# A change to a kernel

A Trainium2 kernel in raw Bass. Each change is traced through the code before it is run; then its result is given, and at the end why.

## The inputs

From the reference program:

~~~python
D_MODEL = 1024
BATCH = 1
SEQ = 256
DEPTH = 2
N_EVEN = (DEPTH + 1) // 2
N_ODD = DEPTH // 2
DN_ALPHA = (2.0 * DEPTH) ** 0.25
DN_BETA = (8.0 * DEPTH) ** -0.25
LN_EPS = 1e-5
MIX_WIDTH_A = D_MODEL // 2
MIX_WIDTH_B = D_MODEL // 2
CHUNK = 128
GM_GROUPS = 4
GM_GROUP_DIM = MIX_WIDTH_A // GM_GROUPS
DA_HEADS = 4
DA_HEAD_DIM = MIX_WIDTH_B // DA_HEADS // 2
DA_V_DIM = 2 * DA_HEAD_DIM
Q_BLOCK = 128
EVEN_IN = 2 * MIX_WIDTH_A + 3 * MIX_WIDTH_B
RET_HEADS = 4
RET_QK_DIM = D_MODEL // RET_HEADS
RET_V_DIM = 2 * D_MODEL // RET_HEADS
RET_CHUNK = 128
ODD_IN = 2 * D_MODEL + 4 * D_MODEL
D_FF = 7 * D_MODEL // 2
N_EXPERTS = 8
TOP_K = 2
kernel_name = 'hybrid_gmlp_diffattn_retention_moe_deepnorm'
F32 = jnp.float32
~~~

The reference program's inputs, by name, type and shape:

~~~text
x: float32 [1, 256, 1024]
even_w_in: float32 [1, 1024, 2560]
even_w_s: float32 [1, 4, 128, 128]
even_b_s: float32 [1, 4, 128]
even_v_ln_g: float32 [1, 4, 128]
even_v_ln_b: float32 [1, 4, 128]
even_lam_q1: float32 [1, 64]
even_lam_k1: float32 [1, 64]
even_lam_q2: float32 [1, 64]
even_lam_k2: float32 [1, 64]
even_subln_g: float32 [1, 128]
even_w_o: float32 [1, 1024, 1024]
even_ln1_g: float32 [1, 1024]
even_ln1_b: float32 [1, 1024]
ffn_w1: float32 [1, 1024, 3584]
ffn_w3: float32 [1, 1024, 3584]
ffn_w2: float32 [1, 3584, 1024]
even_ln2_g: float32 [1, 1024]
even_ln2_b: float32 [1, 1024]
odd_w_in: float32 [1, 1024, 6144]
odd_gn_g: float32 [1, 4, 512]
odd_w_o: float32 [1, 2048, 1024]
odd_ln1_g: float32 [1, 1024]
odd_ln1_b: float32 [1, 1024]
router_w: float32 [1, 1024, 8]
router_b: float32 [1, 8]
moe_w1: float32 [1, 8, 1024, 3584]
moe_w3: float32 [1, 8, 1024, 3584]
moe_w2: float32 [1, 8, 3584, 1024]
odd_ln2_g: float32 [1, 1024]
odd_ln2_b: float32 [1, 1024]
~~~

## The kernel

This version passes the check below. Parts that the changes do not touch are left out, as marked.

~~~python
import math
from contextlib import ExitStack
import numpy as np
import concourse.bass as bass
from concourse import mybir
F32 = mybir.dt.float32
F32R = mybir.dt.float32r
I32 = mybir.dt.int32
ALU = mybir.AluOpType
ACT = mybir.ActivationFunctionType
AX_X = mybir.AxisListType.X
P = 128
SEQ = 256
T = SEQ // P
D = 1024
KB = D // P
DEPTH = 2
ALPHA = (2.0 * DEPTH) ** 0.25
EPS = 1e-5
COLS = 512
PIECE = 2048
FF = 7 * D // 2
STEPS = FF // COLS
FB = COLS // P
GROUPS = 4
HEADS = 4
DH = 64
LAM_INIT = 0.8 - 0.6 * math.exp(0.0)
RET_HEADS = 4
RET_V = 512
EXPERTS = 8
TILES = 2
ITEMS = TILES * EXPERTS
NOT_CHOSEN = 1000.0
LOWEST = -3.0e38
RAW_SLOTS = 6
SPLIT_SLOTS = 3
PIECES_PER_SWIGLU = 6 * STEPS
EVEN_IN = 0
EVEN_OUT = EVEN_IN + 10
FFN = EVEN_OUT + 4
ODD_IN = FFN + PIECES_PER_SWIGLU
ODD_OUT = ODD_IN + 24
MOE = ODD_OUT + 8
EVEN_ORDER = [2, 3, 4, 1, 0]
ODD_CHUNKS = 12
FFN_EVENTS = T * STEPS
TURN_X, TURN_MIX, TURN_X1, TURN_X2, TURN_O, TURN_X3 = 0, 4, 8, 12, 16, 24
TURN_BANKS = ([4, 5, 6, 7] + [2, 3, 6, 7] + [2, 3, 6, 7] + [0, 1, 2, 3]
              + [0, 1, 2, 3, 0, 1, 2, 3] + [2, 3, 5, 6])
C_IDENT, C_PRECEDES, C_ONES, C_SLOT, C_CAUSAL, C_REV = 0, 128, 256, 384, 512, 640
C_WIDTH = 648
SCORE_COLS = P + SEQ
VEC = dict(ln1=0, ln2=1, gn=2, oln1=3, oln2=4)
def constants():
    table = np.zeros((P, C_WIDTH), np.float32)
# ... lines 57 to 60 left out
    table[:, C_SLOT:C_SLOT + P] = i[None, :]
    table[:, C_CAUSAL:C_CAUSAL + P] = i[:, None] <= i[None, :]
    table[:, C_REV:C_REV + EXPERTS] = EXPERTS - np.arange(EXPERTS)[None, :]
    slopes = (2.0 ** (-8.0 * np.arange(1, HEADS + 1) / HEADS)).astype(np.float32)
    q = np.concatenate([np.repeat(i[:, None], P, 1), P + np.repeat(i[:, None], SEQ, 1)], 1)
    k = np.concatenate([np.arange(P), np.arange(SEQ)])[None, :]
    alibi = np.stack([np.where(q >= k, -s * (q - k).astype(np.float32), np.float32(-1e30)) for s in slopes], 1)
# ... lines 68 to 74 left out
def plus(base, n):
    return base + n if not (isinstance(base, int) and base == 0) else n
class Chain:
    def __init__(self, eng, sem):
        self.eng, self.sem, self.n = eng, sem, 0
    def link(self, ins):
        self.n += 1
        ins.then_inc(self.sem, 1)
        self.eng.wait_ge(self.sem, self.n)
def hybrid_trunk(nc, a, out):
    with ExitStack() as ctx:
        place = [16512]
        def sb(name, shape, dt=F32, at=None):
            size = 4 * int(np.prod(shape[1:]))
            if at is None:
                at = place[0]
                place[0] += (size + 31) // 32 * 32
            return nc.alloc_sbuf_tensor_at(name, shape, dt, offset=at)
# ... lines 93 to 96 left out
        def sem(name):
            return ctx.enter_context(nc.semaphore(name))
        psum = [ctx.enter_context(nc.psum_tensor(f"bank{i}", [P, COLS], F32)) for i in range(8)]
# ... lines 100 to 102 left out
        xt_at = region(2 * 16 * SEQ * 4)
# ... lines 104 to 106 left out
        table = sb("table", [P, C_WIDTH])
        vec = sb("vec", [P, 2048])
        bias = sb("bias", [P, HEADS, SCORE_COLS])
        ident = table[:, C_IDENT:C_IDENT + P]
# ... lines 111 to 136 left out
        spare = region(5120)
# ... lines 138 to 143 left out
        tok_hi = sb("tok_hi", [P, T, D], F32R, at=work + 16384)
        tok_lo = sb("tok_lo", [P, T, D], F32R, at=work + 24576)
        slot_hi = sb("slot_hi", [P, KB, P], F32R, at=work + 32768)
        slot_lo = sb("slot_lo", [P, KB, P], F32R, at=work + 36864)
        y_hi = sb("y_hi", [P, D], F32R, at=work + 40960)
        y_lo = sb("y_lo", [P, D], F32R, at=work + 45056)
        pick = sb("pick", [P, T, P], F32R, at=spare)
        pickT = sb("pickT", [P, SEQ], F32R, at=spare + 1024)
# ... lines 152 to 154 left out
        rb = sb("rb", [P, EXPERTS], at=spare + 2816)
        slot_no = sb("slot_no", [P, T, ITEMS], at=spare + 2848)
        gate = sb("gate", [P, T, ITEMS], at=spare + 2976)
        plan_f = sb("plan_f", [P, 6, 32], at=spare + 3104)
        plan = sb("plan", [P, 2, ITEMS], I32, at=spare + 3872)
        route = sb("route", [P, 10, T, EXPERTS], at=spare + 4000)
        assert place[0] <= nc.sbuf_usable_end
        def cols(first, n):
            return small[:, first:first + n]
# ... lines 164 to 175 left out
        piece_used = sem("piece_used")
# ... lines 177 to 194 left out
        silu_ready, g_ready, g_turned = sem("silu_ready"), sem("g_ready"), sem("g_turned")
        gT_hi_ready, gT_lo_ready = sem("gT_hi_ready"), sem("gT_lo_ready")
        tok_hi_ready, tok_lo_ready = sem("tok_hi_ready"), sem("tok_lo_ready")
        wr_hi_ready, wr_ready, logits_done = sem("wr_hi_ready"), sem("wr_ready"), sem("logits_done")
        gap_ready, odds_ready = sem("gap_ready"), sem("odds_ready")
        mask_ready, places_done, plan_ready = sem("mask_ready"), sem("places_done"), sem("plan_ready")
        pick_ready, gathered, pick_turned = sem("pick_ready"), sem("gathered"), sem("pick_turned")
        slot_hi_ready, slot_lo_ready, pickT_ready = sem("slot_hi_ready"), sem("slot_lo_ready"), sem("pickT_ready")
        y_hi_ready, y_lo_ready, scattered, added = sem("y_hi_ready"), sem("y_lo_ready"), sem("scattered"), sem("added")
        vector_step = sem("vector_step")
# ... lines 205 to 211 left out
        def _(sp):
# ... lines 213 to 217 left out
            def swiglu_stream(n, base, w1, w3, w2):
                def up(n, base, j):
                    for i, w in enumerate((w3, w1)):
                        for half in range(2):
                            load(n + 2 * i + half, base, col_piece(w, half, j * COLS), 4, COLS)
                def down(n, base, j):
                    for half in range(2):
                        load(n + half, base, row_piece(w2, j * 2 + half), 2, D)
                up(n, base, 0)
                with sp.Fori(1, STEPS) as j:
                    here = base + (j - 1) * 6
                    up(n + 4, here, j)
                    down(n + 8, here, j - 1)
                down(n + 4 + 6 * (STEPS - 1), base, STEPS - 1)
# ... lines 232 to 240 left out
            for pair in range(8):
                load(ODD_OUT + pair, 0, row_piece(a["odd_w_o"], pair), 2, D)
            sp.wait_ge(plan_ready, 1)
            with sp.Fori(0, TILES) as tile:
                with sp.Fori(0, EXPERTS) as e:
                    item = tile * EXPERTS + e
                    runs = sp.value_load(plan[0:1, 0, bass.ds(item, 1)], min_val=0, max_val=1)
                    before = sp.value_load(plan[0:1, 1, bass.ds(item, 1)], min_val=0, max_val=ITEMS - 1)
                    with sp.If(runs > 0):
                        w1, w3, w2 = (a[n][bass.ds(e, 1), :, :].rearrange("o k n -> (o k) n")
                                      for n in ("moe_w1", "moe_w3", "moe_w2"))
                        swiglu_stream(MOE, before * PIECES_PER_SWIGLU, w1, w3, w2)
            for t in range(T):
                sp.wait_ge(x_ready, 3 * T + t + 1)
                sp.dma_start(out[t * P:(t + 1) * P, :], x[:, t, :]).then_inc(stored, 16)
            sp.wait_ge(stored, 16 * T)
        @block.gpsimd
        def _(pool):
            for t in range(T):
                pool.dma_start(x[:, t, :], a["x"][t * P:(t + 1) * P, :]).then_inc(x_landed, 16)
            pool.dma_start(table[:], a["table"]).then_inc(table_landed, 16)
            pool.dma_start(bias[:], a["alibi"]).then_inc(bias_landed, 16)
            for i, n in enumerate(("even_lam_q1", "even_lam_k1", "even_lam_q2", "even_lam_k2")):
                pool.dma_start(lam_in[:, i, :], a[n].partition_broadcast(P)).then_inc(gating_landed, 16)
            pool.dma_start(v_gain[:], a["even_v_ln_g"].partition_broadcast(P)).then_inc(gating_landed, 16)
            pool.dma_start(v_bias[:], a["even_v_ln_b"].partition_broadcast(P)).then_inc(gating_landed, 16)
            pool.dma_start(gate_w[:], a["even_w_s_t"]).then_inc(gating_landed, 16)
            pool.dma_start(b_s[:], a["even_b_s_t"]).then_inc(gating_landed, 16)
            pool.dma_start(sub_gain[:], a["even_subln_g"].partition_broadcast(P)).then_inc(gating_landed, 16)
            def norm_vectors(at, names, width):
                for i, n in enumerate(names):
                    pool.dma_start(vec[:, i * width:(i + 1) * width],
                                   a[n].partition_broadcast(P)).then_inc(vec_landed[at], 16)
            norm_vectors(0, ("even_ln1_g", "even_ln1_b"), D)
            pool.wait_ge(bias_used, 1)
            pool.dma_start(bias[:], a["decay"]).then_inc(decay_landed, 16)
            pool.wait_ge(x_ready, T)
            norm_vectors(1, ("even_ln2_g", "even_ln2_b"), D)
            pool.wait_ge(x_ready, 2 * T)
            norm_vectors(2, ("odd_gn_g",), 2048)
            pool.wait_ge(o_ready, RET_HEADS)
            norm_vectors(3, ("odd_ln1_g", "odd_ln1_b"), D)
            pool.dma_start(wr[:], a["router_w"].rearrange("(k p) e -> p k e", p=P)).then_inc(router_landed, 16)
            pool.dma_start(rb[:], a["router_b"].partition_broadcast(P)).then_inc(router_landed, 16)
            pool.wait_ge(x_ready, 3 * T)
            norm_vectors(4, ("odd_ln2_g", "odd_ln2_b"), D)
        @block.tensor
        def _(pe):
            def split_product(acc, hi, lo, b_hi, b_lo, start, stop):
                pe.matmul(acc, hi, b_hi, start=start, stop=False)
                pe.matmul(acc, hi, b_lo, start=False, stop=False)
                return pe.matmul(acc, lo, b_hi, start=False, stop=stop)
            def col_product(n, base, half, banks, hi, lo):
                pe.wait_ge(lo_ready, plus(base, n + 1))
                s = n % SPLIT_SLOTS
                for k in range(4):
# ... lines 297 to 321 left out
            def turn_x(first_group, src=x):
                for i in range(4):
                    turn(first_group + i, src, 2 * i)
                pe.wait_ge(xt_lo_ready, first_group + 4)
            def linear(n, number, banks, hold=2):
                if number >= hold:
                    pe.wait_ge(lin_read, number - hold + 1)
                for half in range(2):
                    col_product(n + half, 0, half, banks, xt_hi, xt_lo)
            def swiglu(n, base, events, hi, lo, tiles, y_banks):
                h3, h1 = [0, 1][:tiles], [2, 3][:tiles] if tiles == 2 else [1]
                def up(n, base, done):
                    for half in range(2):
                        col_product(n + half, base, half, h3, hi, lo)
                    if done is not None:
                        pe.wait_ge(gT_lo_ready, done)
                    for half in range(2):
                        col_product(n + 2 + half, base, half, h1, hi, lo)
                def down(n, base, start, stop):
                    for half in range(2):
                        row_product(n + half, base, 2 * half, y_banks, gT_hi, gT_lo,
                                    start and half == 0, stop and half == 1)
                def turn_g(done):
                    for t in range(tiles):
                        pe.wait_ge(g_ready, plus(done, t + 1))
                        for b in range(FB):
                            last = pe.transpose(psum[h1[t]][:, b * P:(b + 1) * P], g[:, t, b * P:(b + 1) * P], ident)
                        last.then_inc(g_turned, 1)
                up(n, base, None)
                turn_g(events)
                up(n + 4, base, plus(events, tiles))
                down(n + 8, base, True, False)
                turn_g(plus(events, tiles))
                with pe.Fori(2, STEPS) as j:
                    here = base + (j - 1) * 6
                    now = events + j * tiles
                    up(n + 4, here, now)
                    down(n + 8, here, False, False)
                    turn_g(now)
                pe.wait_ge(gT_lo_ready, plus(events, STEPS * tiles))
                down(n + 4 + 6 * (STEPS - 1), base, False, True)
            pe.wait_ge(table_landed, 16)
            pe.wait_ge(x_landed, 16 * T)
# ... lines 365 to 504 left out
            for t in range(T):
                last = pe.matmul(psum[1][:, 2 * EXPERTS:3 * EXPERTS], ones, masks[:, t, :], start=(t == 0), stop=(t == 1))
            last.then_inc(places_done, 1)
            pe.wait_ge(plan_ready, 1)
            pe.wait_ge(tok_lo_ready, 1)
            with pe.Fori(0, TILES) as tile:
                with pe.Fori(0, EXPERTS) as e:
                    item = tile * EXPERTS + e
                    runs = pe.value_load(plan[0:1, 0, bass.ds(item, 1)], min_val=0, max_val=1)
                    before = pe.value_load(plan[0:1, 1, bass.ds(item, 1)], min_val=0, max_val=ITEMS - 1)
                    with pe.If(runs > 0):
                        pe.wait_ge(pick_ready, before + 1)
                        pe.wait_ge(added, before * 4)
                        for banks, tok in (((2, 3), tok_hi), ((6, 7), tok_lo)):
                            for k in range(KB):
                                for t in range(T):
                                    last = pe.matmul(psum[banks[k // 4]][:, (k % 4) * P:(k % 4 + 1) * P],
                                                     tok[:, t, k * P:(k + 1) * P], pick[:, t, :],
                                                     start=(t == 0), stop=(t == T - 1))
                        last.then_inc(gathered, 1)
                        for t in range(T):
                            last = pe.transpose(psum[1][:, t * P:(t + 1) * P], pick[:, t, :].bitcast(F32), ident)
                        last.then_inc(pick_turned, 1)
                        pe.wait_ge(slot_lo_ready, before + 1)
                        pe.wait_ge(pickT_ready, before + 1)
                        swiglu(MOE, before * PIECES_PER_SWIGLU, before * STEPS + FFN_EVENTS,
                               slot_hi, slot_lo, 1, [[4, 5]])
                        pe.wait_ge(y_lo_ready, before + 1)
                        for t in range(T):
                            for h in range(2):
                                bank = psum[(2, 3, 6, 7)[2 * t + h]]
                                c = slice(h * COLS, (h + 1) * COLS)
                                pe.matmul(bank[:], pickT[:, t * P:(t + 1) * P], y_hi[:, c], start=True, stop=False)
                                pe.matmul(bank[:], pickT[:, t * P:(t + 1) * P], y_lo[:, c],
                                          start=False, stop=True).then_inc(scattered, 1)
        @block.scalar
        def _(act):
            done = [0]
            def hi_part(n, base, landings):
                act.wait_ge(landed[n % RAW_SLOTS], plus(landings, 16 * (n // RAW_SLOTS + 1)))
                if not isinstance(base, int) or n >= SPLIT_SLOTS:
                    act.wait_ge(piece_used, plus(base, n + 1 - SPLIT_SLOTS))
                act.activation(w_hi[:, n % SPLIT_SLOTS, :], raw[:, n % RAW_SLOTS, :], ACT.Copy).then_inc(hi_ready, 1)
            def split_to(n):
                while done[0] < n:
                    hi_part(done[0], 0, 0)
                    done[0] += 1
            def turned_hi(group, blk, banks=None):
                act.wait_ge(turned, group + 1)
                act.activation(xt_hi[:, blk:blk + 2, :], psum[TURN_BANKS[group]][:].rearrange("p (k s) -> p k s", k=2),
                               ACT.Copy).then_inc(xt_hi_ready, 1)
            def read_linear(last_piece, banks, dst, fn=ACT.Copy):
                split_to(last_piece + 2)
                act.wait_ge(piece_used, last_piece + 1)
                for t in range(T):
                    last = act.activation(dst[t], psum[banks[t]][:], fn)
                last.then_inc(lin_read, 1)
            def root(number, dst, src):
                act.wait_ge(var_ready, number)
                act.activation(dst, src, ACT.Sqrt).then_inc(std_ready, 1)
            def swiglu(n, base, landings, events, tiles):
                h1 = [2, 3] if tiles == 2 else [1]
                def silu_step(n, base, now):
                    act.wait_ge(piece_used, plus(base, n + 1))
                    for t in range(tiles):
                        act.activation(silu[:, t, :], psum[h1[t]][:], ACT.Silu).then_inc(silu_ready, 1)
                def turned_g(now):
                    for t in range(tiles):
                        act.wait_ge(g_turned, plus(now, t + 1))
                        act.activation(gT_hi[:, :, t * P:(t + 1) * P], psum[h1[t]][:].rearrange("p (b s) -> p b s", b=FB),
                                       ACT.Copy).then_inc(gT_hi_ready, 1)
                for i in range(done[0] - n if tiles == 2 else 0, 6):
                    hi_part(n + i, base, landings)
                    if i == 5:
                        silu_step(n + 3, base, events)
                turned_g(events)
                with act.Fori(1, STEPS) as j:
                    here = base + (j - 1) * 6
                    land = landings + (j - 1) * 16
                    now = events + j * tiles
                    for i in range(2, 6):
                        hi_part(n + 4 + i, here, land)
                    silu_step(n + 7, here, now)
                    for i in range(6, 8):
                        hi_part(n + 4 + i, here, land)
                    turned_g(now)
# ... lines 591 to 633 left out
            root(3, std[:, 0:T], var_eps[:, 0:T])
            for i in range(4):
                turned_hi(TURN_X1 + i, 2 * i)
            swiglu(FFN, 0, 0, 0, T)
            done[0] = ODD_IN
            split_to(ODD_IN + 2)
            root(4, std[:, 0:T], var_eps[:, 0:T])
# ... lines 641 to 668 left out
            act.wait_ge(router_landed, 32)
            act.activation(wr_hi[:], wr[:], ACT.Copy).then_inc(wr_hi_ready, 1)
            for i in range(4):
                turned_hi(TURN_X3 + i, 2 * i)
            act.wait_ge(gap_ready, 1)
            act.activation(odds, gap, ACT.Exp).then_inc(odds_ready, 1)
            act.wait_ge(plan_ready, 1)
            with act.Fori(0, TILES) as tile:
                with act.Fori(0, EXPERTS) as e:
                    item = tile * EXPERTS + e
                    runs = act.value_load(plan[0:1, 0, bass.ds(item, 1)], min_val=0, max_val=1)
                    before = act.value_load(plan[0:1, 1, bass.ds(item, 1)], min_val=0, max_val=ITEMS - 1)
                    with act.If(runs > 0):
                        act.wait_ge(gathered, before + 1)
                        for i in range(2):
                            last = act.activation(slot_hi[:, 4 * i:4 * i + 4, :],
                                                  psum[2 + i][:].rearrange("p (k s) -> p k s", k=4), ACT.Copy)
                        last.then_inc(slot_hi_ready, 1)
                        act.wait_ge(pick_turned, before + 1)
                        act.activation(pickT[:], psum[1][:, 0:SEQ], ACT.Copy).then_inc(pickT_ready, 1)
                        pieces = before * PIECES_PER_SWIGLU
                        swiglu(MOE, pieces, before * (16 * STEPS), before * STEPS + FFN_EVENTS, 1)
                        act.wait_ge(piece_used, pieces + (MOE + PIECES_PER_SWIGLU))
                        for h in range(2):
                            act.activation(y_hi[:, h * COLS:(h + 1) * COLS], psum[4 + h][:],
                                           ACT.Copy).then_inc(y_hi_ready, 1)
            root(10, std[:, 0:T], var_eps[:, 0:T])
        @block.vector
        def _(dve):
            own = Chain(dve, vector_step)
            done = [0]
            def lo_part(n, base):
                dve.wait_ge(hi_ready, plus(base, n + 1))
                dve.tensor_tensor(w_lo[:, n % SPLIT_SLOTS, :], raw[:, n % RAW_SLOTS, :],
                                  w_hi[:, n % SPLIT_SLOTS, :].bitcast(F32), ALU.subtract).then_inc(lo_ready, 1)
            def split_to(n):
                while done[0] < n:
                    lo_part(done[0], 0)
                    done[0] += 1
# ... lines 708 to 716 left out
            def layer_norm(number, root_no, last_piece, banks):
                if banks:
                    split_to(last_piece + 1)
                    dve.wait_ge(piece_used, last_piece + 1)
                for t in range(T):
                    for h in range(2):
                        part = x[:, t, h * COLS:(h + 1) * COLS]
                        if banks:
                            ins = dve.scalar_tensor_tensor(out=part, in0=part, scalar=ALPHA, in1=psum[banks[t][h]][:],
                                                           op0=ALU.mult, op1=ALU.add)
                            if (t, h) == (1, 1):
                                own.link(ins)
                for t in range(T):
                    for h in range(2):
                        ins = dve.bn_stats(stats[:, 2 * t + h, :], x[:, t, h * COLS:(h + 1) * COLS])
                own.link(ins)
                for t in range(T):
                    ins = dve.bn_aggr(mean_var[:, t, :], stats[:, 2 * t:2 * t + 2, :])
                own.link(ins)
                own.link(dve.tensor_copy(var_eps[:, 0:T], mean_var[:, 0:T, 1]))
                inverse_root(root_no, rstd[:, 0:T], var_eps[:, 0:T], std[:, 0:T])
                dve.wait_ge(vec_landed[(0, 1, 3, 4)[number]], 32)
                for t in range(T):
                    own.link(dve.tensor_scalar(x[:, t, :], x[:, t, :], mean_var[:, t, 0:1], rstd[:, t:t + 1],
                                               ALU.subtract, ALU.mult))
                    own.link(dve.tensor_tensor(x[:, t, :], x[:, t, :], vec[:, 0:D], ALU.mult))
                    dve.tensor_tensor(x[:, t, :], x[:, t, :], vec[:, D:2 * D], ALU.add).then_inc(x_ready, 1)
            def swiglu(n, base, events, tiles):
                h3, h1 = [0, 1][:tiles], [2, 3] if tiles == 2 else [1]
                def product(now):
                    for t in range(tiles):
                        dve.wait_ge(silu_ready, plus(now, t + 1))
                        dve.tensor_tensor(g[:, t, :], silu[:, t, :], psum[h3[t]][:], ALU.mult).then_inc(g_ready, 1)
                def turned_g(now):
                    for t in range(tiles):
                        dve.wait_ge(gT_hi_ready, plus(now, t + 1))
                        dve.tensor_tensor(gT_lo[:, :, t * P:(t + 1) * P], psum[h1[t]][:].rearrange("p (b s) -> p b s", b=FB),
                                          gT_hi[:, :, t * P:(t + 1) * P].bitcast(F32), ALU.subtract).then_inc(gT_lo_ready, 1)
                for i in range(done[0] - n if tiles == 2 else 0, 6):
                    lo_part(n + i, base)
                product(events)
                turned_g(events)
                with dve.Fori(1, STEPS) as j:
                    here = base + (j - 1) * 6
                    now = events + j * tiles
                    for i in range(2, 6):
                        lo_part(n + 4 + i, here)
                    product(now)
                    for i in range(6, 8):
                        lo_part(n + 4 + i, here)
                    turned_g(now)
# ... lines 768 to 890 left out
            split_to(EVEN_OUT + 6)
            for i in range(4):
                turned_lo(TURN_X1 + i, 2 * i)
            swiglu(FFN, 0, 0, T)
            done[0] = ODD_IN
            layer_norm(1, 4, ODD_IN - 1, [[4, 5], [6, 7]])
            split_to(ODD_IN + 2)
# ... lines 898 to 1007 left out
                own.link(dve.tensor_tensor(plan_f[:, i + 1, 16:32], plan_f[:, i, 16:32],
                                           plan_f[:, i, 16 - 2 ** i:32 - 2 ** i], ALU.add))
            own.link(dve.tensor_tensor(plan_f[:, 5, 16:32], plan_f[:, 4, 16:32], plan_f[:, 0, 16:32], ALU.subtract))
            dve.tensor_copy(plan[:, 0, :], plan_f[:, 0, 16:32])
            own.link(dve.tensor_copy(plan[:, 1, :], plan_f[:, 5, 16:32]))
            dve.sem_inc(plan_ready, 1)
            with dve.Fori(0, TILES) as tile:
                with dve.Fori(0, EXPERTS) as e:
                    item = tile * EXPERTS + e
                    runs = dve.value_load(plan[0:1, 0, bass.ds(item, 1)], min_val=0, max_val=1)
                    before = dve.value_load(plan[0:1, 1, bass.ds(item, 1)], min_val=0, max_val=ITEMS - 1)
                    with dve.If(runs > 0):
                        dve.wait_ge(pick_turned, before)
                        for t in range(T):
                            ins = dve.tensor_scalar(pick[:, t, :], table[:, C_SLOT:C_SLOT + P],
                                                    slot_no[:, t, bass.ds(item, 1)], None, ALU.is_equal)
                        ins.then_inc(pick_ready, 1)
                        dve.wait_ge(slot_hi_ready, before + 1)
                        for i in range(2):
                            ins = dve.tensor_copy(slot_lo[:, 4 * i:4 * i + 4, :],
                                                  psum[6 + i][:].rearrange("p (k s) -> p k s", k=4))
                        ins.then_inc(slot_lo_ready, 1)
                        swiglu(MOE, before * PIECES_PER_SWIGLU, before * STEPS + FFN_EVENTS, 1)
                        for h in range(2):
                            c = slice(h * COLS, (h + 1) * COLS)
                            dve.wait_ge(y_hi_ready, before * 2 + (h + 1))
                            ins = dve.tensor_tensor(y_lo[:, c], psum[4 + h][:], y_hi[:, c].bitcast(F32), ALU.subtract)
                        ins.then_inc(y_lo_ready, 1)
                        for t in range(T):
                            for h in range(2):
                                part = x[:, t, h * COLS:(h + 1) * COLS]
                                dve.wait_ge(scattered, before * 4 + (2 * t + h + 1))
                                dve.wait_ge(added, before * 4)
                                dve.scalar_tensor_tensor(out=part, in0=psum[(2, 3, 6, 7)[2 * t + h]][:],
                                                         scalar=gate[:, t, bass.ds(item, 1)], in1=part,
                                                         op0=ALU.mult, op1=ALU.add).then_inc(added, 1)
            own.link(dve.memset(stats[:], 0.0))
            layer_norm(3, 10, None, None)
def kernel(**inputs):
# ... lines 1047 to 1052 left out
    table, alibi, decay = constants()
# ... lines 1054 to 1065 left out
    for name, value in arrays.items():
        value = _np.ascontiguousarray(value)
        feed[f"in_{name}"] = value
        aps[name] = nc.dram_tensor(f"in_{name}", value.shape, _mybir.dt.from_np(value.dtype), kind="ExternalInput").ap()
    out = nc.dram_tensor("out_x", (SEQ, D), F32, kind="ExternalOutput").ap()
# ... lines 1071 to 1074 left out
~~~

## The check

Each version is built for the chip and then run in the instruction-level simulator with its race detector on. The run must end, and the outputs must be finite and agree with the reference within bounds. A version can fail by a data race, a semaphore race, a deadlock, NaN or inf, wrong values, a read of memory that it has not written, or a refusal by the build. The simulator fills memory that was never written with NaN and refuses most reads of bytes that still belong to an earlier tile. The race detector takes semaphore waits and drains, with what follows from them, as order. Queue order serves between TensorE's matmuls and transposes, except in the row-tile case below; on another engine it does not order a compute instruction's write after an earlier compute instruction's read, whatever the distance. It also counts as data races, when nothing orders them, two engines on one PSUM bank and 32-partition quadrant, reads included; two matmuls from different row tiles of one tiling mode into one bank and quadrant; and two Pool instructions in which different Q7 cores both read or both write the same 16 partitions, the cores being counted from each operand's start partition. A wait on an engine's compute instruction covers its earlier compute instructions. Most reads of SBUF or PSUM bytes last written under another tensor's name are refused, padding included.

## Change 1, to the kernel above

~~~diff
--- before.py
+++ after.py
@@ -48,8 +48,8 @@
 TURN_X, TURN_MIX, TURN_X1, TURN_X2, TURN_O, TURN_X3 = 0, 4, 8, 12, 16, 24
 TURN_BANKS = ([4, 5, 6, 7] + [2, 3, 6, 7] + [2, 3, 6, 7] + [0, 1, 2, 3]
               + [0, 1, 2, 3, 0, 1, 2, 3] + [2, 3, 5, 6])
-C_IDENT, C_PRECEDES, C_ONES, C_SLOT, C_CAUSAL, C_REV = 0, 128, 256, 384, 512, 640
-C_WIDTH = 648
+C_IDENT, C_PRECEDES, C_ONES, C_SLOT, C_CAUSAL, C_REV, C_ITEM = 0, 128, 256, 384, 512, 640, 648
+C_WIDTH = 664
 SCORE_COLS = P + SEQ
 VEC = dict(ln1=0, ln2=1, gn=2, oln1=3, oln2=4)
 def constants():
@@ -61,6 +61,7 @@
     table[:, C_SLOT:C_SLOT + P] = i[None, :]
     table[:, C_CAUSAL:C_CAUSAL + P] = i[:, None] <= i[None, :]
     table[:, C_REV:C_REV + EXPERTS] = EXPERTS - np.arange(EXPERTS)[None, :]
+    table[:, C_ITEM:C_ITEM + ITEMS] = np.arange(ITEMS)[None, :]
     slopes = (2.0 ** (-8.0 * np.arange(1, HEADS + 1) / HEADS)).astype(np.float32)
     q = np.concatenate([np.repeat(i[:, None], P, 1), P + np.repeat(i[:, None], SEQ, 1)], 1)
     k = np.concatenate([np.arange(P), np.arange(SEQ)])[None, :]
@@ -155,9 +156,12 @@
         rb = sb("rb", [P, EXPERTS], at=spare + 2816)
         slot_no = sb("slot_no", [P, T, ITEMS], at=spare + 2848)
         gate = sb("gate", [P, T, ITEMS], at=spare + 2976)
+        own_slot = sb("own_slot", [P, T, 1])
         plan_f = sb("plan_f", [P, 6, 32], at=spare + 3104)
-        plan = sb("plan", [P, 2, ITEMS], I32, at=spare + 3872)
-        route = sb("route", [P, 10, T, EXPERTS], at=spare + 4000)
+        plan = sb("plan", [P, 3, ITEMS + 2], I32, at=spare + 3872)
+        route = sb("route", [P, 10, T, EXPERTS], at=spare + 4096)
+        order = sb("order", [P, ITEMS, ITEMS], at=xt_at)
+        plan_g = sb("plan_g", [P, 3, ITEMS + 2], at=xt_at + 1024)
         assert place[0] <= nc.sbuf_usable_end
         def cols(first, n):
             return small[:, first:first + n]
@@ -198,6 +202,7 @@
         wr_hi_ready, wr_ready, logits_done = sem("wr_hi_ready"), sem("wr_ready"), sem("logits_done")
         gap_ready, odds_ready = sem("gap_ready"), sem("odds_ready")
         mask_ready, places_done, plan_ready = sem("mask_ready"), sem("places_done"), sem("plan_ready")
+        slot_copied, pick_begun = sem("slot_copied"), sem("pick_begun")
         pick_ready, gathered, pick_turned = sem("pick_ready"), sem("gathered"), sem("pick_turned")
         slot_hi_ready, slot_lo_ready, pickT_ready = sem("slot_hi_ready"), sem("slot_lo_ready"), sem("pickT_ready")
         y_hi_ready, y_lo_ready, scattered, added = sem("y_hi_ready"), sem("y_lo_ready"), sem("scattered"), sem("added")
@@ -241,15 +246,13 @@
             for pair in range(8):
                 load(ODD_OUT + pair, 0, row_piece(a["odd_w_o"], pair), 2, D)
             sp.wait_ge(plan_ready, 1)
-            with sp.Fori(0, TILES) as tile:
-                with sp.Fori(0, EXPERTS) as e:
-                    item = tile * EXPERTS + e
-                    runs = sp.value_load(plan[0:1, 0, bass.ds(item, 1)], min_val=0, max_val=1)
-                    before = sp.value_load(plan[0:1, 1, bass.ds(item, 1)], min_val=0, max_val=ITEMS - 1)
-                    with sp.If(runs > 0):
-                        w1, w3, w2 = (a[n][bass.ds(e, 1), :, :].rearrange("o k n -> (o k) n")
-                                      for n in ("moe_w1", "moe_w3", "moe_w2"))
-                        swiglu_stream(MOE, before * PIECES_PER_SWIGLU, w1, w3, w2)
+            with sp.Fori(0, ITEMS) as k:
+                runs = sp.value_load(plan[0:1, 0, bass.ds(k + 1, 1)], min_val=0, max_val=1)
+                e = sp.value_load(plan[0:1, 2, bass.ds(k + 1, 1)], min_val=0, max_val=EXPERTS - 1)
+                with sp.If(runs > 0):
+                    w1, w3, w2 = (a[n][bass.ds(e, 1), :, :].rearrange("o k n -> (o k) n")
+                                  for n in ("moe_w1", "moe_w3", "moe_w2"))
+                    swiglu_stream(MOE, k * PIECES_PER_SWIGLU, w1, w3, w2)
             for t in range(T):
                 sp.wait_ge(x_ready, 3 * T + t + 1)
                 sp.dma_start(out[t * P:(t + 1) * P, :], x[:, t, :]).then_inc(stored, 16)
@@ -284,6 +287,22 @@
             pool.dma_start(rb[:], a["router_b"].partition_broadcast(P)).then_inc(router_landed, 16)
             pool.wait_ge(x_ready, 3 * T)
             norm_vectors(4, ("odd_ln2_g", "odd_ln2_b"), D)
+            def build_pick(k):
+                item = pool.value_load(plan[0:1, 1, bass.ds(k + 1, 1)], min_val=0, max_val=ITEMS - 1)
+                pool.tensor_copy(own_slot[:], slot_no[:, :, bass.ds(item, 1)]).then_inc(slot_copied, 1)
+                pool.wait_ge(slot_copied, plus(k, 1))
+                pool.sem_inc(pick_begun, 1)
+                for t in range(T):
+                    last = pool.tensor_scalar(pick[:, t, :], table[:, C_SLOT:C_SLOT + P], own_slot[:, t, :],
+                                              None, ALU.is_equal)
+                last.then_inc(pick_ready, 1)
+            pool.wait_ge(plan_ready, 1)
+            build_pick(0)
+            with pool.Fori(0, ITEMS) as k:
+                runs = pool.value_load(plan[0:1, 0, bass.ds(k + 1, 1)], min_val=0, max_val=1)
+                with pool.If(runs > 0):
+                    pool.wait_ge(pick_turned, k + 1)
+                    build_pick(k + 1)
         @block.tensor
         def _(pe):
             def split_product(acc, hi, lo, b_hi, b_lo, start, stop):
@@ -328,7 +347,10 @@
                     pe.wait_ge(lin_read, number - hold + 1)
                 for half in range(2):
                     col_product(n + half, 0, half, banks, xt_hi, xt_lo)
-            def swiglu(n, base, events, hi, lo, tiles, y_banks):
+            def nothing():
+                pass
+            def swiglu(n, base, events, hi, lo, tiles, y_banks, after_first=nothing, after_second=nothing,
+                       before_last=nothing):
                 h3, h1 = [0, 1][:tiles], [2, 3][:tiles] if tiles == 2 else [1]
                 def up(n, base, done):
                     for half in range(2):
@@ -348,8 +370,10 @@
                             last = pe.transpose(psum[h1[t]][:, b * P:(b + 1) * P], g[:, t, b * P:(b + 1) * P], ident)
                         last.then_inc(g_turned, 1)
                 up(n, base, None)
+                after_first()
                 turn_g(events)
                 up(n + 4, base, plus(events, tiles))
+                after_second()
                 down(n + 8, base, True, False)
                 turn_g(plus(events, tiles))
                 with pe.Fori(2, STEPS) as j:
@@ -358,6 +382,7 @@
                     up(n + 4, here, now)
                     down(n + 8, here, False, False)
                     turn_g(now)
+                before_last()
                 pe.wait_ge(gT_lo_ready, plus(events, STEPS * tiles))
                 down(n + 4 + 6 * (STEPS - 1), base, False, True)
             pe.wait_ge(table_landed, 16)
@@ -505,38 +530,42 @@
             for t in range(T):
                 last = pe.matmul(psum[1][:, 2 * EXPERTS:3 * EXPERTS], ones, masks[:, t, :], start=(t == 0), stop=(t == 1))
             last.then_inc(places_done, 1)
-            pe.wait_ge(plan_ready, 1)
+            def gather(k):
+                pe.wait_ge(pick_ready, plus(k, 1))
+                for banks, tok in (((2, 3), tok_hi), ((6, 7), tok_lo)):
+                    for b in range(KB):
+                        for t in range(T):
+                            last = pe.matmul(psum[banks[b // 4]][:, (b % 4) * P:(b % 4 + 1) * P],
+                                             tok[:, t, b * P:(b + 1) * P], pick[:, t, :],
+                                             start=(t == 0), stop=(t == T - 1))
+                last.then_inc(gathered, 1)
+            def scatter(k):
+                pe.wait_ge(y_lo_ready, plus(k, 1))
+                for t in range(T):
+                    for h in range(2):
+                        bank = psum[(2, 3, 6, 7)[2 * t + h]]
+                        c = slice(h * COLS, (h + 1) * COLS)
+                        pe.matmul(bank[:], pickT[:, t * P:(t + 1) * P], y_hi[:, c], start=True, stop=False)
+                        pe.matmul(bank[:], pickT[:, t * P:(t + 1) * P], y_lo[:, c],
+                                  start=False, stop=True).then_inc(scattered, 1)
             pe.wait_ge(tok_lo_ready, 1)
-            with pe.Fori(0, TILES) as tile:
-                with pe.Fori(0, EXPERTS) as e:
-                    item = tile * EXPERTS + e
-                    runs = pe.value_load(plan[0:1, 0, bass.ds(item, 1)], min_val=0, max_val=1)
-                    before = pe.value_load(plan[0:1, 1, bass.ds(item, 1)], min_val=0, max_val=ITEMS - 1)
-                    with pe.If(runs > 0):
-                        pe.wait_ge(pick_ready, before + 1)
-                        pe.wait_ge(added, before * 4)
-                        for banks, tok in (((2, 3), tok_hi), ((6, 7), tok_lo)):
-                            for k in range(KB):
-                                for t in range(T):
-                                    last = pe.matmul(psum[banks[k // 4]][:, (k % 4) * P:(k % 4 + 1) * P],
-                                                     tok[:, t, k * P:(k + 1) * P], pick[:, t, :],
-                                                     start=(t == 0), stop=(t == T - 1))
-                        last.then_inc(gathered, 1)
+            gather(0)
+            with pe.Fori(0, ITEMS) as k:
+                runs = pe.value_load(plan[0:1, 0, bass.ds(k + 1, 1)], min_val=0, max_val=1)
+                with pe.If(runs > 0):
+                    def turn_pick():
+                        pe.wait_ge(added, k * 4 + 4)
                         for t in range(T):
-                            last = pe.transpose(psum[1][:, t * P:(t + 1) * P], pick[:, t, :].bitcast(F32), ident)
+                            last = pe.transpose(psum[2][:, t * P:(t + 1) * P], pick[:, t, :].bitcast(F32), ident)
                         last.then_inc(pick_turned, 1)
-                        pe.wait_ge(slot_lo_ready, before + 1)
-                        pe.wait_ge(pickT_ready, before + 1)
-                        swiglu(MOE, before * PIECES_PER_SWIGLU, before * STEPS + FFN_EVENTS,
-                               slot_hi, slot_lo, 1, [[4, 5]])
-                        pe.wait_ge(y_lo_ready, before + 1)
-                        for t in range(T):
-                            for h in range(2):
-                                bank = psum[(2, 3, 6, 7)[2 * t + h]]
-                                c = slice(h * COLS, (h + 1) * COLS)
-                                pe.matmul(bank[:], pickT[:, t * P:(t + 1) * P], y_hi[:, c], start=True, stop=False)
-                                pe.matmul(bank[:], pickT[:, t * P:(t + 1) * P], y_lo[:, c],
-                                          start=False, stop=True).then_inc(scattered, 1)
+                    def gather_next():
+                        pe.wait_ge(pickT_ready, k + 1)
+                        gather(k + 1)
+                    pe.wait_ge(slot_lo_ready, k + 1)
+                    swiglu(MOE, k * PIECES_PER_SWIGLU, k * STEPS + FFN_EVENTS, slot_hi, slot_lo, 1, [[4, 5]],
+                           after_first=lambda: scatter(k), after_second=turn_pick, before_last=gather_next)
+            runs_n = pe.value_load(plan[0:1, 1, 0:1], min_val=1, max_val=ITEMS - 1)
+            scatter(runs_n)
         @block.scalar
         def _(act):
             done = [0]
@@ -562,7 +591,9 @@
             def root(number, dst, src):
                 act.wait_ge(var_ready, number)
                 act.activation(dst, src, ACT.Sqrt).then_inc(std_ready, 1)
-            def swiglu(n, base, landings, events, tiles):
+            def nothing():
+                pass
+            def swiglu(n, base, landings, events, tiles, split_before, after_first=nothing):
                 h1 = [2, 3] if tiles == 2 else [1]
                 def silu_step(n, base, now):
                     act.wait_ge(piece_used, plus(base, n + 1))
@@ -573,11 +604,11 @@
                         act.wait_ge(g_turned, plus(now, t + 1))
                         act.activation(gT_hi[:, :, t * P:(t + 1) * P], psum[h1[t]][:].rearrange("p (b s) -> p b s", b=FB),
                                        ACT.Copy).then_inc(gT_hi_ready, 1)
-                for i in range(done[0] - n if tiles == 2 else 0, 6):
+                for i in range(split_before, 6):
                     hi_part(n + i, base, landings)
-                    if i == 5:
-                        silu_step(n + 3, base, events)
+                silu_step(n + 3, base, events)
                 turned_g(events)
+                after_first()
                 with act.Fori(1, STEPS) as j:
                     here = base + (j - 1) * 6
                     land = landings + (j - 1) * 16
@@ -634,7 +665,7 @@
             root(3, std[:, 0:T], var_eps[:, 0:T])
             for i in range(4):
                 turned_hi(TURN_X1 + i, 2 * i)
-            swiglu(FFN, 0, 0, 0, T)
+            swiglu(FFN, 0, 0, 0, T, done[0] - FFN)
             done[0] = ODD_IN
             split_to(ODD_IN + 2)
             root(4, std[:, 0:T], var_eps[:, 0:T])
@@ -672,26 +703,35 @@
                 turned_hi(TURN_X3 + i, 2 * i)
             act.wait_ge(gap_ready, 1)
             act.activation(odds, gap, ACT.Exp).then_inc(odds_ready, 1)
-            act.wait_ge(plan_ready, 1)
-            with act.Fori(0, TILES) as tile:
-                with act.Fori(0, EXPERTS) as e:
-                    item = tile * EXPERTS + e
-                    runs = act.value_load(plan[0:1, 0, bass.ds(item, 1)], min_val=0, max_val=1)
-                    before = act.value_load(plan[0:1, 1, bass.ds(item, 1)], min_val=0, max_val=ITEMS - 1)
-                    with act.If(runs > 0):
-                        act.wait_ge(gathered, before + 1)
+            def slots_hi(k):
+                act.wait_ge(gathered, plus(k, 1))
+                for i in range(2):
+                    last = act.activation(slot_hi[:, 4 * i:4 * i + 4, :],
+                                          psum[2 + i][:].rearrange("p (k s) -> p k s", k=4), ACT.Copy)
+                last.then_inc(slot_hi_ready, 1)
+            def rows_hi(k):
+                for h in range(2):
+                    act.activation(y_hi[:, h * COLS:(h + 1) * COLS], psum[4 + h][:], ACT.Copy).then_inc(y_hi_ready, 1)
+            split_to(MOE + 2)
+            slots_hi(0)
+            with act.Fori(0, ITEMS) as k:
+                runs = act.value_load(plan[0:1, 0, bass.ds(k + 1, 1)], min_val=0, max_val=1)
+                more = act.value_load(plan[0:1, 0, bass.ds(k + 2, 1)], min_val=0, max_val=1)
+                with act.If(runs > 0):
+                    pieces = k * PIECES_PER_SWIGLU
+                    def turned_pick():
+                        act.wait_ge(pick_turned, k + 1)
+                        act.activation(pickT[:], psum[2][:, 0:SEQ], ACT.Copy).then_inc(pickT_ready, 1)
+                    act.wait_ge(piece_used, pieces + MOE)
+                    rows_hi(k)
+                    swiglu(MOE, pieces, k * (16 * STEPS), k * STEPS + FFN_EVENTS, 1, 2, after_first=turned_pick)
+                    slots_hi(k + 1)
+                    with act.If(more > 0):
                         for i in range(2):
-                            last = act.activation(slot_hi[:, 4 * i:4 * i + 4, :],
-                                                  psum[2 + i][:].rearrange("p (k s) -> p k s", k=4), ACT.Copy)
-                        last.then_inc(slot_hi_ready, 1)
-                        act.wait_ge(pick_turned, before + 1)
-                        act.activation(pickT[:], psum[1][:, 0:SEQ], ACT.Copy).then_inc(pickT_ready, 1)
-                        pieces = before * PIECES_PER_SWIGLU
-                        swiglu(MOE, pieces, before * (16 * STEPS), before * STEPS + FFN_EVENTS, 1)
-                        act.wait_ge(piece_used, pieces + (MOE + PIECES_PER_SWIGLU))
-                        for h in range(2):
-                            act.activation(y_hi[:, h * COLS:(h + 1) * COLS], psum[4 + h][:],
-                                           ACT.Copy).then_inc(y_hi_ready, 1)
+                            hi_part(MOE + PIECES_PER_SWIGLU + i, pieces, k * (16 * STEPS))
+            runs_n = act.value_load(plan[0:1, 1, 0:1], min_val=1, max_val=ITEMS - 1)
+            act.wait_ge(piece_used, runs_n * PIECES_PER_SWIGLU + MOE)
+            rows_hi(runs_n)
             root(10, std[:, 0:T], var_eps[:, 0:T])
         @block.vector
         def _(dve):
@@ -741,7 +781,9 @@
                                                ALU.subtract, ALU.mult))
                     own.link(dve.tensor_tensor(x[:, t, :], x[:, t, :], vec[:, 0:D], ALU.mult))
                     dve.tensor_tensor(x[:, t, :], x[:, t, :], vec[:, D:2 * D], ALU.add).then_inc(x_ready, 1)
-            def swiglu(n, base, events, tiles):
+            def nothing():
+                pass
+            def swiglu(n, base, events, tiles, split_before, after_first=nothing):
                 h3, h1 = [0, 1][:tiles], [2, 3] if tiles == 2 else [1]
                 def product(now):
                     for t in range(tiles):
@@ -752,10 +794,11 @@
                         dve.wait_ge(gT_hi_ready, plus(now, t + 1))
                         dve.tensor_tensor(gT_lo[:, :, t * P:(t + 1) * P], psum[h1[t]][:].rearrange("p (b s) -> p b s", b=FB),
                                           gT_hi[:, :, t * P:(t + 1) * P].bitcast(F32), ALU.subtract).then_inc(gT_lo_ready, 1)
-                for i in range(done[0] - n if tiles == 2 else 0, 6):
+                for i in range(split_before, 6):
                     lo_part(n + i, base)
                 product(events)
                 turned_g(events)
+                after_first()
                 with dve.Fori(1, STEPS) as j:
                     here = base + (j - 1) * 6
                     now = events + j * tiles
@@ -891,7 +934,7 @@
             split_to(EVEN_OUT + 6)
             for i in range(4):
                 turned_lo(TURN_X1 + i, 2 * i)
-            swiglu(FFN, 0, 0, T)
+            swiglu(FFN, 0, 0, T, done[0] - FFN)
             done[0] = ODD_IN
             layer_norm(1, 4, ODD_IN - 1, [[4, 5], [6, 7]])
             split_to(ODD_IN + 2)
@@ -1008,39 +1051,62 @@
                 own.link(dve.tensor_tensor(plan_f[:, i + 1, 16:32], plan_f[:, i, 16:32],
                                            plan_f[:, i, 16 - 2 ** i:32 - 2 ** i], ALU.add))
             own.link(dve.tensor_tensor(plan_f[:, 5, 16:32], plan_f[:, 4, 16:32], plan_f[:, 0, 16:32], ALU.subtract))
-            dve.tensor_copy(plan[:, 0, :], plan_f[:, 0, 16:32])
-            own.link(dve.tensor_copy(plan[:, 1, :], plan_f[:, 5, 16:32]))
+            numbers = table[:, C_ITEM:C_ITEM + ITEMS]
+            for k in range(ITEMS):
+                ins = dve.scalar_tensor_tensor(out=order[:, k, :], in0=plan_f[:, 5, 16:32], scalar=float(k),
+                                               in1=plan_f[:, 0, 16:32], op0=ALU.is_equal, op1=ALU.mult)
+            own.link(ins)
+            own.link(dve.memset(plan_g[:], 0.0))
+            own.link(dve.tensor_reduce(plan_g[:, 0, 1:ITEMS + 1], order[:], AX_X, ALU.add))
+            for k in range(ITEMS):
+                ins = dve.tensor_tensor(order[:, k, :], order[:, k, :], numbers, ALU.mult)
+            own.link(ins)
+            own.link(dve.tensor_reduce(plan_g[:, 1, 1:ITEMS + 1], order[:], AX_X, ALU.add))
+            own.link(dve.tensor_scalar(plan_g[:, 2, :], plan_g[:, 1, :], EXPERTS - 0.5, -float(EXPERTS), ALU.is_gt, ALU.mult))
+            own.link(dve.tensor_tensor(plan_g[:, 2, :], plan_g[:, 2, :], plan_g[:, 1, :], ALU.add))
+            own.link(dve.tensor_copy(plan_g[:, 1, 0:1], plan_f[:, 4, 31:32]))
+            own.link(dve.tensor_copy(plan[:], plan_g[:]))
+            own.link(dve.memset(pickT[:].bitcast(F32), 0.0))
             dve.sem_inc(plan_ready, 1)
-            with dve.Fori(0, TILES) as tile:
-                with dve.Fori(0, EXPERTS) as e:
-                    item = tile * EXPERTS + e
-                    runs = dve.value_load(plan[0:1, 0, bass.ds(item, 1)], min_val=0, max_val=1)
-                    before = dve.value_load(plan[0:1, 1, bass.ds(item, 1)], min_val=0, max_val=ITEMS - 1)
-                    with dve.If(runs > 0):
-                        dve.wait_ge(pick_turned, before)
-                        for t in range(T):
-                            ins = dve.tensor_scalar(pick[:, t, :], table[:, C_SLOT:C_SLOT + P],
-                                                    slot_no[:, t, bass.ds(item, 1)], None, ALU.is_equal)
-                        ins.then_inc(pick_ready, 1)
-                        dve.wait_ge(slot_hi_ready, before + 1)
+            def slots_lo(k):
+                dve.wait_ge(slot_hi_ready, plus(k, 1))
+                for i in range(2):
+                    ins = dve.tensor_copy(slot_lo[:, 4 * i:4 * i + 4, :],
+                                          psum[6 + i][:].rearrange("p (k s) -> p k s", k=4))
+                ins.then_inc(slot_lo_ready, 1)
+            def rows_lo(k):
+                for h in range(2):
+                    c = slice(h * COLS, (h + 1) * COLS)
+                    dve.wait_ge(y_hi_ready, k * 2 + (h + 1))
+                    ins = dve.tensor_tensor(y_lo[:, c], psum[4 + h][:], y_hi[:, c].bitcast(F32), ALU.subtract)
+                ins.then_inc(y_lo_ready, 1)
+            def add_rows(k, item):
+                for t in range(T):
+                    for h in range(2):
+                        part = x[:, t, h * COLS:(h + 1) * COLS]
+                        dve.wait_ge(scattered, k * 4 + (2 * t + h + 1))
+                        dve.scalar_tensor_tensor(out=part, in0=psum[(2, 3, 6, 7)[2 * t + h]][:],
+                                                 scalar=gate[:, t, bass.ds(item, 1)], in1=part,
+                                                 op0=ALU.mult, op1=ALU.add).then_inc(added, 1)
+            split_to(MOE + 2)
+            slots_lo(0)
+            with dve.Fori(0, ITEMS) as k:
+                runs = dve.value_load(plan[0:1, 0, bass.ds(k + 1, 1)], min_val=0, max_val=1)
+                more = dve.value_load(plan[0:1, 0, bass.ds(k + 2, 1)], min_val=0, max_val=1)
+                with dve.If(runs > 0):
+                    last_item = dve.value_load(plan[0:1, 1, bass.ds(k, 1)], min_val=0, max_val=ITEMS - 1)
+                    pieces = k * PIECES_PER_SWIGLU
+                    rows_lo(k)
+                    swiglu(MOE, pieces, k * STEPS + FFN_EVENTS, 1, 2, after_first=lambda: add_rows(k, last_item))
+                    slots_lo(k + 1)
+                    with dve.If(more > 0):
                         for i in range(2):
-                            ins = dve.tensor_copy(slot_lo[:, 4 * i:4 * i + 4, :],
-                                                  psum[6 + i][:].rearrange("p (k s) -> p k s", k=4))
-                        ins.then_inc(slot_lo_ready, 1)
-                        swiglu(MOE, before * PIECES_PER_SWIGLU, before * STEPS + FFN_EVENTS, 1)
-                        for h in range(2):
-                            c = slice(h * COLS, (h + 1) * COLS)
-                            dve.wait_ge(y_hi_ready, before * 2 + (h + 1))
-                            ins = dve.tensor_tensor(y_lo[:, c], psum[4 + h][:], y_hi[:, c].bitcast(F32), ALU.subtract)
-                        ins.then_inc(y_lo_ready, 1)
-                        for t in range(T):
-                            for h in range(2):
-                                part = x[:, t, h * COLS:(h + 1) * COLS]
-                                dve.wait_ge(scattered, before * 4 + (2 * t + h + 1))
-                                dve.wait_ge(added, before * 4)
-                                dve.scalar_tensor_tensor(out=part, in0=psum[(2, 3, 6, 7)[2 * t + h]][:],
-                                                         scalar=gate[:, t, bass.ds(item, 1)], in1=part,
-                                                         op0=ALU.mult, op1=ALU.add).then_inc(added, 1)
+                            lo_part(MOE + PIECES_PER_SWIGLU + i, pieces)
+            runs_n = dve.value_load(plan[0:1, 1, 0:1], min_val=1, max_val=ITEMS - 1)
+            rows_lo(runs_n)
+            last_item = dve.value_load(plan[0:1, 1, bass.ds(runs_n, 1)], min_val=0, max_val=ITEMS - 1)
+            add_rows(runs_n, last_item)
+            dve.wait_ge(added, runs_n * 4 + 4)
             own.link(dve.memset(stats[:], 0.0))
             layer_norm(3, 10, None, None)
 def kernel(**inputs):
~~~

### Trace

1. Hunks in order.
- Constants: `C_ITEM` = 648, `C_WIDTH` = 664, and a row 0..15 in `table`.
- Buffers: `own_slot` is new. `plan` becomes [P,3,18] I32. `route` moves to spare+4096. `order` and `plan_g` sit over the `xt_at` region.
- Semaphores: `slot_copied` and `pick_begun` are new.
- SP: one loop over k, with the expert from `plan[.,2,k+1]`.
- Pool: `build_pick` now writes `pick`, formerly DVE's work.
- PE: `swiglu` gains `after_first` (scatter), `after_second` (transpose of `pick` into bank 2) and `before_last` (next gather). A scatter follows the loop.
- ACT: `split_before`, `after_first=turned_pick`, `rows_hi(k)` at the head of the trip, `slots_hi(k+1)` at its end, and two split pieces ahead if `more`.
- DVE: the matching moves, the compacted plan, and a memset of `pickT`.

2. Space. `plan` takes 3·18·4 = 216 bytes, from spare+3872 to 4088, below 4096. `route` takes 10·2·8·4 = 640 bytes and ends at 4736, below 5120. `plan_f` takes 768 bytes and ends at 3872. `order` takes 1024 bytes and `plan_g` 216, inside a region of 32768 bytes. The growth from `table` is 64 bytes and from `own_slot` about 32. None of these overlaps another here.

3. Plan contents. Suppose n items run. `order[:,k,:]` is the one-hot row of the k-th running item, so `plan_g[0,k+1]` is 1 for k < n. `plan_g[1,k+1]` is the item, and `plan_g[1,0]` is n from `plan_f[:,4,31:32]`. Row 2 is item - 8 where the item exceeds 7.5, otherwise the item. Column 17 is zero from the memset. For k = 15, `ds(k + 2, 1)` reads column 17 of 18, in bounds. With 512 assignments over 8 experts and 128 slots per tile, n stays below 16. Each DVE producer is followed by an `own.link` before its reader.

4. Pool. Does `pick` get overwritten while PE reads it? `build_pick(k+1)` sits behind `pool.wait_ge(pick_turned, k + 1)`. The transposes follow the item's gather on PE, so their increment covers both reads. `own_slot` is read only after `pool.wait_ge(slot_copied, plus(k, 1))`. Its rewrite follows the chain `pick_ready` → PE → `pick_turned`. Both operands are in SBUF, so Pool may take them. `pick_begun` has no waiter in the printed lines and is harmless.

5. Removed `plan_ready` waits on PE and ACT. PE's first plan read follows `gather(0)`, which waits on `pick_ready`. Pool produced that after `plan_ready`. ACT's first plan read follows `slots_hi(0)`, which waits on `gathered`. The order is carried.

6. Trip k = 0, dummy scatter. `rows_hi(0)` reads banks 4 and 5 and writes `y_hi`, and `rows_lo(0)` writes `y_lo`. `scatter(0)` multiplies these by `pickT`, which was memset to 0. `last_item` = `plan[1,0]` = n indexes `gate` legally. The sum adds zero if banks 4 and 5 hold finite old data, whose last writers are partly left out. How the builder treats an F32R operand zeroed through a `bitcast(F32)` is not visible either.

7. PSUM reuse. The gather of k+1 writes banks 2, 3, 6 and 7. DVE's additions are covered by `pe.wait_ge(added, k * 4 + 4)` in `turn_pick`. ACT's read of bank 2 is covered by `pe.wait_ge(pickT_ready, k + 1)`. The next scatter waits on `y_lo_ready`, which DVE raises after `slots_lo`, itself behind `slot_hi_ready`. These accesses are ordered.

8. Does the new order of waits always make progress? Take trip k = 0 with n = `MOE`, base 0. Write piece i for MOE+i.
- ACT before the loop: `split_to(MOE + 2)` gives pieces 0 and 1.
- ACT in `swiglu` with `split_before` = 2: `for i in range(split_before, 6)` gives pieces 2, 3, 4 and 5. Then come `silu_step`, `turned_g` and `after_first()`.
- `after_first` is `turned_pick`, whose first line is `act.wait_ge(pick_turned, k + 1)`, so it waits for 1.
- The next split is in the loop after that call: at j = 1, `hi_part(n + 4 + i, here, land)` with i = 2 is piece 6.

9. PE on the same trip.
- `up(n, base, None)` uses pieces 0 to 3. `after_first()` is `scatter(0)`, which can proceed once `rows_lo(0)` is done.
- `turn_g(events)` waits on `g_ready`, which DVE supplies after ACT's silu.
- `up(n + 4, base, plus(events, tiles))` runs two `col_product` calls for `h3` with pieces 4 and 5, then waits on `gT_lo_ready`, which is supplied. It then runs `col_product(n + 2 + half, ...)` with the inner n already raised by 4, so pieces 6 and 7.
- The printed head of `col_product` is `pe.wait_ge(lo_ready, plus(base, n + 1))`. For piece 6 this asks for MOE+7.
- Only after this `up` does `after_second()` run `turn_pick`, the one place that increments `pick_turned`.

10. Can `lo_ready` reach MOE+7 some other way? DVE makes pieces 0 and 1 by `split_to(MOE + 2)` and pieces 2 to 5 in `for i in range(split_before, 6)`, total MOE+6. Its next is `lo_part(n + 4 + i, here)` with i = 2, piece 6, which begins with `dve.wait_ge(hi_ready, plus(base, n + 1))`, asking for MOE+7. ACT has raised `hi_ready` to MOE+6 and stands at `pick_turned`. Does DVE's own `after_first`, `add_rows`, help? It waits on `scattered` 1 to 4, raised by `scatter(0)`, so it completes and DVE then stops at piece 6.

11. The cycle is therefore closed. PE needs `lo_ready` MOE+7. DVE needs `hi_ready` MOE+7. ACT needs `pick_turned` 1, which PE raises only past its wait. Pool waits on `pick_turned` 1 too, and SP eventually stops for want of used raw slots. The order is fixed in each engine's stream, so timing cannot avoid it. The waits count one increment per piece, as the passing code does. In that code PE transposed `pick` before `swiglu`, so ACT's `pick_turned` wait did not depend on pieces.

12. Remaining places. On the last running trip `gather(n)` uses column n+1, item 0, and its result is never used in a product. `pickT` still holds item n-1 for the final `scatter(runs_n)`. The final `rows_hi` waits on `runs_n * PIECES_PER_SWIGLU + MOE`, the right total. None of these is reached.

13. Weighing. The hang at steps 8 to 11 is certain on every schedule in the first running item. Races looked for on the path before it were all closed by printed waits. Smaller doubts remain about the F32R memset at build and about old data in banks 4 and 5. The forecast is a deadlock on ACT's `pick_turned` wait against PE's wait for piece MOE+6.

Verdict before the run: it deadlocks (chance of passing: 3 in 100).

### Result

The version deadlocked.

~~~text
DeadlockException: Deadlock detected!
simulate(): machine quiescent with 31 timeline(s) still parked — deadlock:
  core 0 I-2746: parked on SemWait { wait: SyncWait { sync_type: semaphore, id: 107, ant_name: Some("lo_ready"), wait_mode: sem_ge_reg, wait_value: None, wait_reg: Some("PE_tmp_2743") }, receive_overhead_ns: 29 }
  core 0 I-3503: parked on SemWait { wait: SyncWait { sync_type: semaphore, id: 169, ant_name: Some("pick_turned"), wait_mode: sem_ge_reg, wait_value: None, wait_reg: Some("Activation_tmp_3432") }, receive_overhead_ns: 8 }
  core 0 I-368: parked on SemWait { wait: SyncWait { sync_type: semaphore, id: 107, ant_name: Some("lo_ready"), wait_mode: sem_ge_reg, wait_value: None, wait_reg: Some("SP_tmp_365") }, receive_overhead_ns: 0 }
  core 0 I-4530: parked on SemWait { wait: SyncWa
~~~

## Trying a fix

Steps 8 to 11 found it: the message shows `Activation` parked on `pick_turned`, `PE` and `SP` on `lo_ready`; the rest is cut. The repair must let ACT supply pieces 6 and 7 first; copying after its loop keeps PE's transpose place, before `gather_next` needs `pickT_ready`.

~~~diff
--- before.py
+++ after.py
@@ -725,5 +725,6 @@
                     act.wait_ge(piece_used, pieces + MOE)
                     rows_hi(k)
-                    swiglu(MOE, pieces, k * (16 * STEPS), k * STEPS + FFN_EVENTS, 1, 2, after_first=turned_pick)
+                    swiglu(MOE, pieces, k * (16 * STEPS), k * STEPS + FFN_EVENTS, 1, 2)
+                    turned_pick()
                     slots_hi(k + 1)
                     with act.If(more > 0):
~~~

ACT now splits all 42 pieces of an item before it waits on `pick_turned`, and PE's loop needs no `pickT_ready`. Bank 2 stays untouched between the transposes and ACT's copy, and `gather_next` still waits for that copy. The remaining risk is a fault that the hang hid: the two pieces split ahead, the last `scatter(runs_n)`, or old values in banks 4 and 5. The printed counts agree, so a pass is likely. Chance of passing: 87 in 100.

The patched version passed the check.

The pass confirms that the cycle is gone and that no second fault lay behind it in the simulator; the patched version was not run on a chip. The patch cures the fault and leaves every wait count as it was. ACT's copy into `pickT` now comes after ACT's weight loop; the rest of the change's new order stands. That ACT gets through all 42 pieces rests on the increments of `piece_used`, which lie in left-out lines; the pass bears it out. Moving `turn_pick` on PE to directly after the first `turn_g(events)` would likely serve too; no run tested it. So letting ACT supply pieces 6 and 7 first is one repair, not one that must be made, as the text before the patch has it.

## Why change 1 failed

The deciding rule comes from the code: each engine runs its waits in program order, so a circle of waits never opens. A chip would hang too: the Trainium skill lists unsatisfiable semaphore waits as a cause of hangs. Before the change PE transposed `pick` ahead of `swiglu`, so ACT's wait for the transposes needed no weight piece of that item.

The trace in hindsight. Steps 8 to 11 decided it, and their counts hold. Step 6 rested on left-out writers of banks 4 and 5 and on the builder's view of the F32R memset. The program was built and simulated, and the patched version keeps both, so both doubts are settled for the simulator. Step 11's remark on SP's raw slots rested on the left-out `load`; the message shows SP parked on `lo_ready`, in keeping with it. Step 12's last gather and final scatter, not reached in the failing run, were reached in the run that passed.

To carry over. When a side task is slipped into a software pipeline of several engines, list for each new wait the work its producer must finish first, and check that none of it needs, directly or through other engines, anything the waiting engine does only after that wait.
